# A change to a kernel

A Trainium2 kernel in raw Bass. Each change is traced through the code before it is run; then its result is given, and at the end why.

## The inputs

From the reference program:

~~~python
D_MODEL = 2048
BATCH = 1
SEQ = 256
DEPTH = 1
DEC_BATCH = 1
DEC_SEQ = 32
PAST_LEN = 256
CHUNK = 64
Q_BLOCK = 128
ROPE_THETA = 500000.0
EPS = 1e-6
A_HEADS = 8
A_KV_HEADS = 2
A_HEAD_DIM = 128
A_ROT = A_HEAD_DIM // 4
A_WIDTH = A_HEADS * A_HEAD_DIM
IDX_HEADS = 16
IDX_DIM = 64
IDX_ROT = IDX_DIM // 4
TOPK_MAX = 256
B_HEADS = 8
Q_LORA = 512
KV_LORA = 512
NOPE_DIM = 128
ROPE_DIM = 64
V_DIM = 128
B_WIDTH = B_HEADS * V_DIM
SPLIT_SIZES = (A_WIDTH, A_KV_HEADS * A_HEAD_DIM, A_KV_HEADS * A_HEAD_DIM, A_WIDTH,
               IDX_HEADS * IDX_DIM, IDX_DIM, IDX_HEADS,
               Q_LORA, KV_LORA, ROPE_DIM, B_WIDTH, 2 * D_MODEL)
PROJ_WIDTH = sum(SPLIT_SIZES)
kernel_name = 'dsa_mla_gated_hybrid_stream_step'
_drawn_inputs = setup_inputs
def setup_inputs(seed: int = 0) -> dict:
    key = jax.random.key(seed)
    ks = jax.random.split(key, 20)
    f32 = jnp.float32
    nrm = lambda k, shape, s: jax.random.normal(k, shape, f32) * s
    return {
        'x_prompt': nrm(ks[0], (BATCH, SEQ, D_MODEL), 1.0),
        'x_sample': nrm(ks[1], (DEC_BATCH, DEC_SEQ, D_MODEL), 1.0),
        'cache_a_k': nrm(ks[2], (DEPTH, DEC_BATCH, PAST_LEN, A_KV_HEADS, A_HEAD_DIM), 1.0),
        'cache_a_v': nrm(ks[3], (DEPTH, DEC_BATCH, PAST_LEN, A_KV_HEADS, A_HEAD_DIM), 1.0),
        'cache_idx_k': nrm(ks[4], (DEPTH, DEC_BATCH, PAST_LEN, IDX_DIM), 1.0),
        'cache_mla_ckv': nrm(ks[5], (DEPTH, DEC_BATCH, PAST_LEN, KV_LORA), 1.0),
        'cache_mla_krope': nrm(ks[6], (DEPTH, DEC_BATCH, PAST_LEN, ROPE_DIM), 1.0),
        'norm_g': 1.0 + nrm(ks[7], (DEPTH, D_MODEL), 0.01),
        'w_in': nrm(ks[8], (DEPTH, D_MODEL, PROJ_WIDTH), D_MODEL ** -0.5),
        'w_uq': nrm(ks[9], (DEPTH, Q_LORA, B_HEADS, NOPE_DIM + ROPE_DIM), Q_LORA ** -0.5),
        'q_norm_g': 1.0 + nrm(ks[10], (DEPTH, Q_LORA), 0.01),
        'kv_norm_g': 1.0 + nrm(ks[11], (DEPTH, KV_LORA), 0.01),
        'w_uk': nrm(ks[12], (DEPTH, KV_LORA, B_HEADS, NOPE_DIM), KV_LORA ** -0.5),
        'w_uv': nrm(ks[13], (DEPTH, KV_LORA, B_HEADS, V_DIM), KV_LORA ** -0.5),
        'w_o_a': nrm(ks[14], (DEPTH, A_WIDTH, D_MODEL), A_WIDTH ** -0.5),
        'w_o_b': nrm(ks[15], (DEPTH, B_WIDTH, D_MODEL), B_WIDTH ** -0.5),
        'w_out': nrm(ks[16], (DEPTH, D_MODEL, D_MODEL), D_MODEL ** -0.5),
        'final_g': 1.0 + nrm(ks[17], (D_MODEL,), 0.01),
    }
def setup_inputs(seed=0):
    import zlib
    import numpy as np
    out = dict(_drawn_inputs(seed))
    spreads = {}
    factors = {'cache_mla_krope': 3.687,
     'norm_g': 5.558,
     'q_norm_g': 8.0,
     'kv_norm_g': 5.511,
     'final_g': 5.651}
    for name, (base, spread) in spreads.items():
        noise = np.random.default_rng([zlib.crc32(name.encode()), seed]).standard_normal(out[name].shape)
        drawn = base * np.exp(spread * noise) if base else spread * noise
        out[name] = __import__('jax').numpy.asarray(drawn.astype(out[name].dtype))
    for name, factor in factors.items():
        out[name] = (out[name] * factor).astype(out[name].dtype)
    return out
~~~

## The kernel

This version passes the check below. Parts that the changes do not touch are left out, as marked.

~~~python
from contextlib import ExitStack
import numpy as np
import concourse.bass as bass
from concourse import mybir
F32 = mybir.dt.float32
F32R = mybir.dt.float32r
ALU = mybir.AluOpType
ACT = mybir.ActivationFunctionType
AX_X = mybir.AxisListType.X
P = 128
D_MODEL = 2048
SEQ, DEC, PAST = 256, 32, 256
NTOK = DEC + SEQ
NKEY = PAST + NTOK
# ... lines 15 to 21 left out
LORA = 512
KD = D_MODEL // P
KL = LORA // P
KH = KD // 2
# ... lines 26 to 29 left out
A_SCALE = A_DIM ** -0.5
B_SCALE = (NOPE + ROPE) ** -0.5
COL_AQ, COL_AK, COL_AV, COL_AGATE, COL_IQ, COL_IK, COL_IW, COL_CQ, COL_CKV, COL_KR, COL_BGATE, COL_MG, PROJ = (
    0, 1024, 1280, 1536, 2560, 3584, 3648, 3664, 4176, 4688, 4752, 5776, 9872)
TOK = [(SEQ, DEC), (0, P), (P, P)]
NEW = PAST
PROMPT = PAST + DEC
ORDERED = [(PAST + DEC, 0, SEQ), (PAST, SEQ, DEC)]
ASKED = slice(CHUNK, NTOK)
QUARTER = KD // 4
PARTS = [(0, 2), (2, 2), (4, 2), (6, 2), (8, 4), (12, 4)]
WARM = 10
# ... lines 42 to 47 stand in the diff
STEP_FILL_A = 2 * G_FILL_A
STEP_UQ = 2 * G_FILL_B
STEP_UKT = STEP_UQ + 4
STEP_UK = STEP_UKT + 2
STEP_UV = STEP_UK + 2
STEP_FILL_B = STEP_UV + 2
LATE = STEP_FILL_B - STEP_UQ
STEP_UVR = STEP_FILL_B + 8
STEP_MG = STEP_UVR + 2
STEP_GATE = STEP_MG + 16
STEP_Y = STEP_GATE + 16
STEP_OUT = STEP_Y + 16
# ... lines 60 to 62 left out
def pieces_done(q):
    return 5 if q in (2 * STEP_UK, 2 * STEP_MG) else 1
# ... lines 65 to 68 left out
def piece_cols(q):
    if STEP_UQ <= q // 2 < STEP_UKT:
        return slice(768 * (q % 2), 768 * (q % 2) + 768)
    return slice(1024 * (q % 2), 1024 * (q % 2) + 1024)
def small_cols(k, n):
    first = 1024 * (k % KH // QUARTER) + P * (k % QUARTER)
    return slice(first, first + P * n)
# ... lines 76 to 78 left out
class Tally:
    def __init__(self, sem):
        self.sem, self.n, self.it, self.per = sem, 0, None, 0
    def add(self, ins):
        ins.then_inc(self.sem, 1)
# ... lines 84 to 88 left out
        self.it, self.per, self.start = it, per, self.n
    def leave(self, turns):
        assert self.n - self.start == self.per, (self.n - self.start, self.per)
# ... lines 92 to 102 left out
def filling(turn, units, filled):
    left = FILLING - filled
    return range(filled + turn * left // (units + 1), filled + (turn + 1) * left // (units + 1)) if turn >= 0 else ()
# ... lines 106 to 109 left out
UK_BANKS = (0, 2, 3, 1)
# ... lines 111 to 117 left out
    run = len(IDX_UNITS) // 4
# ... lines 119 to 125 left out
def hybrid_layer(nc, d):
# ... lines 127 to 134 left out
    w_out = rows(d["w_out"], KD)
    ctx = ExitStack()
    with ctx:
        def sem(name):
            return ctx.enter_context(nc.semaphore(name))
        def at(name, shape, offset, dtype=F32):
            t = nc.alloc_sbuf_tensor_at(name, shape, dtype, offset=offset)
            end = offset + 4 * int(np.prod(shape[1:]))
            assert end <= nc.sbuf_usable_end, (name, end)
            return t, end
        def row(start, *parts):
            made = []
            for name, shape, *dtype in parts:
                t, start = at(name, shape, start, *dtype)
                start = -(-start // 32) * 32
                made.append(t)
            return (*made, start)
        (norm_g, x_hi, x_lo, small_t, raw, w_hi, w_lo, ident, ones, rope_tab, lora_g, small_u, x_rstd, o_base) = row(
            -(-nc.sbuf_base // 64) * 64,
            ("norm_g_sb", [P, KD]), ("x_hi", [P, KD, NTOK], F32R), ("x_lo", [P, KD, NTOK], F32R), ("small_t", [P, 16]),
            ("raw", [P, RAW, 2048]),
            ("w_hi", [P, 2, 2048], F32R), ("w_lo", [P, 2, 2048], F32R), ("ident_sb", [P, P]), ("ones", [P, P]),
            ("rope_sb", [P, 6, NTOK]), ("lora_g", [P, 2, KL]), ("small_u", [P, 12]),
            ("x_rstd", [P, 1, NTOK]))
        ss, var, root, rstd = (small_t[:, 4 * i:4 * i + 4] for i in range(4))
        mx, neg_mx, sum_p, inv_p = (small_u[:, 3 * i:3 * i + 3] for i in range(4))
        o_t, arena = at("o_t", [P, 16, NTOK], o_base)
        z_stage, z_shuf, z_cos, sq_z, lat_var, lat_r, _ = row(
# ... lines 163 to 168 stand in the diff
        kr_t, _ = at("kr_t", [P, 2, NKEY], arena)
        x_t, _ = at("x_t", [P, KD, NTOK], at_y)
        x_sq, x_ss, x_var, x_root, w_iw, w_iwg, d_end = row(at_x, ("x_sq", [P, KD, NTOK]), ("x_ss", [P, NTOK]), ("x_var", [P, NTOK]),
                                               ("x_root", [P, NTOK]), ("w_iw", [P, KD, IDX_HEADS]),
                                               ("w_iwg", [P, KD, 32]))
        assert d_end <= at_y
        probs_a, probs_ta, aq_t, ka_t, va_past, kv_tok, work, at_l = row(
            at_y, ("probs_a", [P, AHEAD + 2, PAST + DEC]), ("probs_ta", [P, 2, 3, P]),
            ("aq_t", [P, 8, NTOK]), ("ka_t", [P, A_KV, NKEY]), ("va_past", [P, 2, 256]), ("kv_tok", [P, 3, 512]),
            ("work", [P, 3, PAST + DEC]))
        cq_hi, cq_lo, ckv_tok, iw_tok, top8, iw_four, sel, _ = row(
            at_l, ("cq_hi", [P, KL, NTOK], F32R), ("cq_lo", [P, KL, NTOK], F32R), ("ckv_tok", [P, 3, LORA]),
            ("iw_tok", [P, 3, IDX_HEADS]), ("top8", [P, 2, 8]), ("iw_four", [P, 4]),
            ("sel", [P, IDX_HEADS]))
        ckv_past, score, s_end = row(at_y, ("ckv_past", [P, KL, PAST]), ("score", [P, 3, PAST + DEC]))
        relu_ring, _ = at("relu_ring", [P, 4, 512], at_l)
        iq_t, _ = at("iq_t", [P, 8, NTOK], at_f)
        lora_z, _ = at("lora_z", [P, 2, KL, NTOK], at_f)
        ik_t, ik_z, kr_swap, iw_q, _ = row(at_x, ("ik_t", [P, NKEY]), ("ik_z", [P, NTOK]), ("kr_swap", [P, NTOK]),
                                           ("iw_q", [P, NTOK]))
        ckv_hi, ckv_lo, _ = row(at_x, ("ckv_hi", [P, KL, NKEY], F32R), ("ckv_lo", [P, KL, NKEY], F32R))
        probs_b, probs_tb, p_end = row(at_x, ("probs_b", [P, AHEAD + 1, PAST + DEC]), ("probs_tb", [P, 2, 3, P]))
        assert p_end <= at_f - 32 * NTOK
# ... lines 192 to 194 left out
        vb, v_end = at("vb", [P, 2, 1024], at_v)
        qr_swap, at_q = at("qr_swap", [P, 4, NTOK], at_v)
        q_abs, q_end = at("q_abs", [P, 2, LORA], at_q)
        assert max(v_end, q_end) <= at_l
        qa_hi, qa_lo, o_abs, a_end = row(at_l, ("qa_hi", [P, 2, KL, P], F32R), ("qa_lo", [P, 2, KL, P], F32R),
                                         ("o_abs", [P, 2, P]))
        o_lat, _ = at("o_lat", [P, 2, KL, P], at_l)
        assert a_end <= at_l + 32 * NTOK
        ckv_old, _ = at("ckv_old", [P, 2, LORA], at_l + 32 * NTOK + 4 * LORA)
        merge_g, _ = at("merge_g", [P, 32, NTOK], at_f - 32 * NTOK)
# ... lines 205 to 208 left out
        h_tok, _ = at("h_tok", [P, 3, D_MODEL], at_f - 32 * NTOK)
        final_g, h_sum, h_sq, h_ss, _ = row(
            at_y + 64 * NTOK, ("final_g_sb", [P, D_MODEL]), ("h_sum", [P, 2, 3, 512]), ("h_sq", [P, 512]),
            ("h_ss", [P, 3, 5]))
        m_s, _ = at("m_s", [P, KD, DEC], arena)
        ps = ctx.enter_context(nc.psum_tensor("ps", [P, 8, 512], F32))
        small = ps[:, 4, 0:NTOK]
        def pair(n):
            return ps[:, 2 * (n % 2):2 * (n % 2) + 2, 0:NTOK]
        def tokens_of(group):
            return ASKED if G_IQ <= group < G_AK else slice(0, NTOK)
        def z_slot(group):
# ... lines 221 to 226 stand in the diff
        small_landed = [sem(f"small_landed{i}") for i in range(len(PARTS))]
        hi_begun, lo_begun = sem("hi_begun"), sem("lo_begun")
        halves_cleared = sem("halves_cleared")
        rope_landed, lora_g_landed = sem("rope_landed"), sem("lora_g_landed")
        consts_landed, past_landed, va_landed = sem("consts_landed"), sem("past_landed"), sem("va_landed")
        ckv_past_landed, res_landed, fg_landed = sem("ckv_past_landed"), sem("res_landed"), sem("fg_landed")
        xsq_done, xss_done, xsum_ready, xvar_done, xroot_done = (
            sem(n) for n in ("xsq_done", "xss_done", "xsum_ready", "xvar_done", "xroot_done"))
        xhi_done, xlo_done = sem("xhi_done"), sem("xlo_done")
        small_copied, roped, tr_ready, tr_copied = (sem(n) for n in ("small_copied", "roped", "tr_ready", "tr_copied"))
        idx_ready, relu_done, idx_added = sem("idx_ready"), sem("relu_done"), sem("idx_added")
        sq_done, sumsq_ready, lat_var_done, lat_root_done, lat_normed = (
            sem(n) for n in ("sq_done", "sumsq_ready", "lat_var_done", "lat_root_done", "lat_normed"))
        lat_hi, lat_lo, past_lat_hi, past_lat_lo, tok_ready, tok_copied = (
            sem(n) for n in ("lat_hi", "lat_lo", "past_lat_hi", "past_lat_lo", "tok_ready",
                             "tok_copied"))
        h_weighted, h_rstd, h_ready_act = sem("h_weighted"), sem("h_rstd"), sem("h_ready_act")
        h_ready_pool = sem("h_ready_pool")
        ones_set, h_cleared, gate_mixed = sem("ones_set"), sem("h_cleared"), sem("gate_mixed")
        scores_ready, scores_read, neg_ready, p_ready, pn_ready = (
            sem(n) for n in ("scores_ready", "scores_read", "neg_ready", "p_ready", "pn_ready"))
        pt_ready, pt_copied, o_ready, o_copied = (sem(n) for n in ("pt_ready", "pt_copied", "o_ready", "o_copied"))
        uq_ready, uq_copied, q_roped = sem("uq_ready"), sem("uq_copied"), sem("q_roped")
        qabs_ready, qabs_copied, qat_ready, qa_hi_done, qa_lo_done = (
            sem(n) for n in ("qabs_ready", "qabs_copied", "qat_ready", "qa_hi_done", "qa_lo_done"))
        ckv_old_landed, oabs_ready, oabs_copied, oabs_turned = (
            sem(n) for n in ("ckv_old_landed", "oabs_ready", "oabs_copied", "oabs_turned"))
        uk_ready, uk_copied, uv_ready, uv_copied = (sem(n) for n in ("uk_ready", "uk_copied", "uv_ready", "uv_copied"))
        gate_ready, gate_used, gated_hi_done, gated_lo_done = (
            sem(n) for n in ("gate_ready", "gate_used", "gated_hi_done", "gated_lo_done"))
        y_read, m_done, merge_done = sem("y_read"), sem("m_done"), sem("merge_done")
        raw_read, rows_ready, h_added, h_squared, h_ready = (
            sem(n) for n in ("raw_read", "rows_ready", "h_added", "h_squared", "h_ready"))
        h_var_done, h_root_done = sem("h_var_done"), sem("h_root_done")
        pads_cleared, probs_padded, sq_added = sem("pads_cleared"), sem("probs_padded"), sem("sq_added")
        quarters_moved, unasked_cleared = sem("quarters_moved"), sem("unasked_cleared")
        iw_landed, iw_cleared, iw_weighted, iw_ready, first_landed = (
            sem(n) for n in ("iw_landed", "iw_cleared", "iw_weighted", "iw_ready", "first_landed"))
        ident_landed, idx_out = sem("ident_landed"), sem("idx_out")
        cos_done, selected, masks_copied = sem("cos_done"), sem("selected"), sem("masks_copied")
        dve_self = sem("dve_self")
        kv_out, ckv_out, y_out = sem("kv_out"), sem("ckv_out"), sem("y_out")
# ... lines 269 to 274 stand in the diff
                dst = raw[:, k0 // KH, small_cols(k0, n)].rearrange("p (k n) -> p k n", k=n)
                sp.dma_start(dst, d["w_small"][:, k0:k0 + n, :]).then_inc(small_landed[i], 16)
                sp.dma_start(x_t[:, k0:k0 + n, :], d["x_t"][:, k0:k0 + n, :]).then_inc(x_landed[i], 16)
            def load(step, src, it=0, part=slice(0, 2048)):
                if step - RAW in DIRECT and isinstance(it, int):
# ... lines 280 to 287 stand in the diff
                with sp.Fori(0, turns) as it:
                    for j in range(4):
                        load(steps_of(group) + j, w_in[:, KH * (j % 2):KH * (j % 2) + KH,
                                                       bass.ds(it * 512 + (col + 256 * (j // 2)), 256)], it)
            for j in range(8):
                col = COL_IQ + 256 * (j // 2)
                if j < 2:
                    sp.wait_ge(x_landed[len(PARTS) - 3 + j], 16)
                if j == 0:
                    for p, done in enumerate((first_landed, raw_landed[2])):
                        dst = raw[:, 2, 1024 * p:1024 * p + 1024].rearrange("p (k n) -> p k n", k=PIECE)
                        sp.dma_start(dst, w_in[:, PIECE * p:PIECE * p + PIECE, col:col + 256]).then_inc(done, 16)
                    continue
                load(steps_of(G_IQ) + j, w_in[:, KH * (j % 2):KH * (j % 2) + KH, col:col + 256])
            for j in range(4):
                col = COL_AK + 256 * (j // 2)
                load(STEP_AK + j, w_in[:, KH * (j % 2):KH * (j % 2) + KH, col:col + 256])
# ... lines 305 to 307 left out
            for j in range(4):
                load(STEP_UQ + j, w_uq[:, :, 384 * j:384 * j + 384], part=slice(0, 4 * 384))
            for j in range(2):
                load(STEP_UKT + j, d["w_ukt"][:, 4 * j:4 * j + 4, :])
            for j in range(2):
                load(STEP_UK + j, w_uk[:, :, 512 * j:512 * j + 512])
            for j in range(2):
                load(STEP_UV + j, w_uv[:, :, 512 * j:512 * j + 512])
            load_w_in(G_FILL_B, 2, COL_MG + P * merge_tile(G_FILL_B))
            for j in range(2):
                load(STEP_UVR + j, w_uv[:, :, 512 * j:512 * j + 512])
            for j in range(4):
                col = COL_MG + P * merge_tile(G_MG) + 256 * (j // 2)
                load(STEP_MG + j, w_in[:, KH * (j % 2):KH * (j % 2) + KH, col:col + 256])
            load_w_in(G_MG + 2, 3, COL_MG + P * merge_tile(G_MG + 2))
            load_w_in(G_GATE, 2, COL_AGATE)
            load_w_in(G_GATE + 4, 2, COL_BGATE)
            with sp.Fori(0, 4) as it:
                for j in range(4):
# ... lines 327 to 333 stand in the diff
                (t0, n) = TOK[tt]
                if by_act:
                    sp.wait_ge(h_ready_act, count)
                elif count == 0:
                    sp.wait_ge(h_ready_pool, 1)
                else:
                    sp.wait_ge(h_ready, count)
                cols = slice(part * D_MODEL // parts, (part + 1) * D_MODEL // parts)
                dst = d["y_sample"] if tt == 0 else d["y_prompt"][t0:t0 + n, :]
                sp.dma_start(dst[:, cols], h_tok[0:n, tt, cols]).then_inc(y_out, 16)
            sp.wait_ge(y_out, 8 * 16)
        @block.gpsimd
        def _(pool):
# ... lines 347 to 424 left out
            pool.wait_ge(lat_normed, 2 * KL)
# ... lines 426 to 441 left out
        def _(pe):
            def three(out, hi, lo, x_h, x_l, first, last):
                nc.tensor.matmul(out, hi, x_h, start=first, stop=False)
                nc.tensor.matmul(out, hi, x_l, start=False, stop=False)
                return nc.tensor.matmul(out, lo, x_h, start=False, stop=last)
            def weights(step, k):
                cols = 1536 if STEP_UQ <= step < STEP_UKT else 2048
                return [w[:, step % 2, 0:cols].rearrange("p (k n) -> p k n", k=k) for w in (w_hi, w_lo)]
            def tile_part(step, group, half, m, ks, x_h, x_l):
                hi, lo = weights(step, KH)
                cols, t = slice(m * P, (m + 1) * P), tokens_of(group)
                for k in ks:
                    last = three(pair(group)[:, m, t], hi[:, k, cols], lo[:, k, cols], x_h[:, KH * half + k, t],
                                 x_l[:, KH * half + k, t], half == 0 and k == 0, half == 1 and k == KH - 1)
                return last
            def half_group(step, group, half, x_h, x_l, it=0, between=None):
                for p in range(2):
                    if p and between:
                        between()
                    pe.wait_ge(lo_done, 2 * (step + RAW * it) + p + 1)
                    ks = range(PIECE * p, PIECE * p + PIECE)
                    tile_part(step, group, half, 0, ks, x_h, x_l)
                    tile_part(step, group, half, 1, ks, x_h, x_l).then_inc(step_done, 1)
            def fill(first_group, part):
                for i in part:
# ... lines 467 to 472 left out
                    if i % KH == 0:
                        pe.wait_ge(lo_done, 2 * steps_of(group) + piece + 1)
                    last = tile_part(steps_of(group) + half, group, half, m, [PIECE * p + k], x_hi, x_lo)
                    if i % KH == KH - 1:
                        last.then_inc(step_done, 1)
# ... lines 478 to 499 left out
            for k in range(KD):
# ... lines 501 to 505 left out
                elif k in (2, QUARTER + 2, KH, KH + QUARTER):
                    pe.wait_ge(lo_done, k // QUARTER + 1)
                pe.wait_ge(xlo_done, k + 1)
                hi, lo = (w[:, half, small_cols(k, 1)] for w in (w_hi, w_lo))
                last = three(small, hi, lo, x_hi[:, k, :], x_lo[:, k, :], k == 0, k == KD - 1)
                if k % QUARTER == QUARTER - 1:
                    last.then_inc(step_done, 1)
# ... lines 513 to 527 left out
            for i in range(IDX_PIECES):
# ... lines 529 to 534 left out
                for u in units_after(i)[::2]:
# ... lines 536 to 539 left out
                    for j, h in enumerate(heads):
                        for odd in range(2):
                            rows64 = slice(64 * odd, 64 * odd + 64)
# ... lines 543 to 568 left out
            pe.wait_ge(lat_normed, 2 * KL)
            pe.wait_ge(past_lat_lo, 2)
            for k in range(KL):
                last = nc.tensor.transpose(ps[0:DEC, 4, k * P:(k + 1) * P], lora_z[:, 1, k, SEQ:NTOK], ident[:])
            last.then_inc(tok_ready, 1)
            def scores(u):
# ... lines 575 to 578 left out
                if branch == "B" and kind == 0:
                    for k in range(KL):
                        three(ps[:, bank, 0:nk], qa_hi[:, h, k, :], qa_lo[:, h, k, :], ckv_hi[:, k, 0:nk], ckv_lo[:, k, 0:nk],
# ... lines 582 to 603 left out
            def values(u):
# ... lines 605 to 612 left out
                if branch == "B" and kind == 0:
                    for k in range(KL):
                        cols = slice(k * P, (k + 1) * P)
# ... lines 616 to 649 left out
            for j in range(4):
                step = STEP_UQ + j
                pe.wait_ge(lo_done, 2 * step + 2)
                hi, lo = weights(step, KL)
                for i in range(3):
# ... lines 655 to 659 left out
                    for k in range(KL):
                        cols = slice(i * P, (i + 1) * P)
                        last = three(ps[:, (n + 2) % 4, 0:NTOK], hi[:, k, cols], lo[:, k, cols], cq_hi[:, k, :], cq_lo[:, k, :], k == 0, k == KL - 1)
                    last.then_inc(uq_ready, 1)
            pe.wait_ge(uq_copied, 11)
            for j in range(2):
                step = STEP_UKT + j
                pe.wait_ge(raw_landed[step % RAW], landed(step))
                turned = raw[:, step % RAW, :].rearrange("p (h n) -> p h n", h=4)
# ... lines 669 to 672 left out
            def turn_q_abs():
                pe.wait_ge(qabs_copied, 2)
                for j in range(2):
                    for k in range(KL):
                        last = nc.tensor.transpose(ps[:, 6 + j, k * P:(k + 1) * P], q_abs[:, j, k * P:(k + 1) * P], ident[:])
                    last.then_inc(qat_ready, 1)
            prompt = slice(PROMPT, PROMPT + SEQ)
            for h in range(B_HEADS):
                step = STEP_UK + h // 4
                if h % 4 == 0:
                    pe.wait_ge(lo_done, 2 * step + 2)
                if h == 3:
                    pe.wait_ge(uq_copied, 12)
                elif h >= 4:
                    pe.wait_ge(uk_copied, h - 3)
                hi, lo = weights(step, KL)
                cols = slice((h % 4) * P, (h % 4 + 1) * P)
                for k in range(KL):
                    last = three(ps[:, UK_BANKS[h % 4], 0:SEQ], hi[:, k, cols], lo[:, k, cols], ckv_hi[:, k, prompt],
                                 ckv_lo[:, k, prompt], k == 0, k == KL - 1)
                last.then_inc(uk_ready, 1)
                if h == 1:
                    turn_q_abs()
            for n in range(4):
                step, w = STEP_UV + n // 2, n % 2
                if w == 0:
                    pe.wait_ge(lo_done, 2 * step + 2)
# ... lines 700 to 710 stand in the diff
            pe.wait_ge(ckv_old_landed, 16)
            attention(N_A, len(UNITS), G_FILL_B, 0)
            for j in range(2):
                step = STEP_UVR + j
                pe.wait_ge(raw_landed[step % RAW], landed(step))
                raw_uv = raw[:, step % RAW, :].rearrange("p (k n) -> p k n", k=KL)
                for k in range(KL):
                    for i in range(4):
                        last = nc.tensor.matmul(ps[DEC * i:DEC * i + DEC, 4 + j, 0:P], o_lat[:, j, k, DEC * i:DEC * i + DEC],
                                                raw_uv[:, k, P * i:P * i + P], start=k == 0, stop=k == KL - 1)
                        if k == i == 0:
                            last.then_inc(step_done, 2)
# ... lines 723 to 729 left out
            def branch_out(step, group, b, it=0):
                if isinstance(it, int) and group == 0:
# ... lines 732 to 734 left out
                hi, lo = weights(step, KH)
                for p in range(2):
                    pe.wait_ge(lo_done, 2 * (step + RAW * it) + p + 1)
                    for m in range(2):
                        for k in range(PIECE * p, PIECE * p + PIECE):
                            cols = slice(m * P, (m + 1) * P)
                            last = three(ps[:, 2 - 2 * b + m, 0:NTOK], hi[:, k, cols], lo[:, k, cols],
                                         og_hi[:, 8 * b + k, :], og_lo[:, 8 * b + k, :], k == 0, k == KH - 1)
                    last.then_inc(step_done, 1)
# ... lines 744 to 750 left out
            def half_rows_out(b, s, p, tt, cols, bank, first, clears=True):
                step, (t0, n) = STEP_OUT + 4 * b + s, TOK[tt]
                hi, lo = (w[:, :, cols] for w in weights(step, 4))
                out = ps[:, bank, first:first + 256]
                for i in (2 * p, 2 * p + 1):
                    k = 4 * s + i
                    nc.tensor.matmul(out, m_hi[:, k, t0:t0 + n], hi[:, i, :], start=clears and k == 0, stop=False,
                                     skip_group_check=True)
                    nc.tensor.matmul(out, m_hi[:, k, t0:t0 + n], lo[:, i, :], start=False, stop=False,
                                     skip_group_check=True)
                    last = nc.tensor.matmul(out, m_lo[:, k, t0:t0 + n], hi[:, i, :], start=False, stop=k == KD - 1,
                                            skip_group_check=True)
                return last
            def rows_out(b, s, p, tt):
# ... lines 765 to 775 stand in the diff
                last.then_inc(raw_read, 1)
            for b in range(4):
                if b >= 2:
                    pe.wait_ge(h_added, 3 * (b - 1))
# ... lines 780 to 787 stand in the diff
                        if s == 3 and p == 1:
                            last.then_inc(rows_ready, 1)
                        if b == 3:
                            half_rows_out(b, s, p, 2, *LAST_HALVES[0], 0)
                            last = half_rows_out(b, s, p, 2, *LAST_HALVES[1], 0)
# ... lines 793 to 799 stand in the diff
                        pe.wait_ge(lo_done, 2 * (STEP_OUT + 12 + s) + p + 1)
                        last = rows_out(3, s, p, 1) if part is None else half_rows_out(3, s, p, 2, *part, 0)
                last.then_inc(rows_ready, 1)
        @block.scalar
        def _(act):
            def piece_hi(q, it=0):
# ... lines 806 to 815 stand in the diff
            def to_stage(group):
                act.wait_ge(step_done, 2 * steps_of(group) + 4)
                if group == G_SMALL:
                    nc.scalar.copy(z_stage[:, 0, 0, :], small)
                    nc.scalar.copy(z_stage[0:ROPE, 0, 1, :], small[ROPE:2 * ROPE, :]).then_inc(pair_read, 1)
                    return
                if group == G_AQ:
                    act.wait_ge(pair_read, G_AQ)
                if group >= G_AQ:
                    act.wait_ge(stage_used, max(rotated_before(group) - 1, G_AK + 1))
                elif group >= G_IQ + 3:
                    act.wait_ge(stage_used, group - 3)
                t = tokens_of(group)
                nc.scalar.copy(z_slot(group)[:, :, t], pair(group)[:, :, t]).then_inc(pair_read, 1)
# ... lines 830 to 833 left out
            for i, (k0, n) in enumerate(PARTS):
                cols = small_cols(k0, n)
                act.wait_ge(small_landed[i], 16)
                nc.scalar.copy(w_hi[:, k0 // KH, cols], raw[:, k0 // KH, cols])\
                    .then_inc(hi_begun if i in (0, 2) else hi_done, 1)
# ... lines 839 to 844 left out
            for half in range(2):
                split_hi(2 + half)
                ks = slice(KH * half, KH * half + KH)
                nc.scalar.activation(x_sq[:, ks, :], x_t[:, ks, :], ACT.Square).then_inc(xsq_done, 1)
            to_stage(G_SMALL)
            for g in range(G_IQ, G_AK):
                for p in range(4):
# ... lines 852 to 857 left out
                    if g == G_IQ + 1 and p == 1:
                        for a, b in ((0, 32), (32, 0)):
                            nc.scalar.copy(kr_swap[a:a + 32, :], z_stage[b:b + 32, 0, 1, :]).then_inc(small_copied, 1)
# ... lines 861 to 881 left out
            for g in range(G_CQ, G_AQ):
# ... lines 883 to 885 left out
                if g == G_CQ + 1:
                    act.wait_ge(idx_added, len(IDX_UNITS))
                    for c in range(1, 4):
                        nc.scalar.copy(relu_ring[0:DEC, c, 0:PAST + DEC], score[DEC * c:DEC * c + DEC, 0, :])                            .then_inc(quarters_moved, 1)
                b = (g - G_CQ) // 2
                if g == G_CQ + 1:
                    for tt, (_, n) in enumerate(TOK):
                        act.wait_ge(tr_ready, 2 + tt)
                        nc.scalar.copy(kv_tok[0:n, tt, 256:512], ps[0:n, 4 + tt, 0:256]).then_inc(tr_copied, 1)
                if g == G_CQ + 2:
# ... lines 896 to 898 left out
                    for c in range(2):
                        cols = slice(2 * c, 2 * c + 2)
                        nc.scalar.copy(ckv_hi[:, cols, 0:PAST], ckv_past[:, cols, :]).then_inc(past_lat_hi, 1)
# ... lines 902 to 906 left out
            for g in range(G_AQ, G_FILL_A):
                split_hi(2 * g + 2)
                if g == G_FILL_A - 1:
                    act.wait_ge(lat_normed, 2 * KL)
                    nc.scalar.copy(cq_hi[:], lora_z[:, 0, :, :]).then_inc(lat_hi, 1)
                    for to, t0, n in ORDERED:
                        last = nc.scalar.copy(ckv_hi[:, :, to:to + n], lora_z[:, 1, :, t0:t0 + n])
# ... lines 914 to 922 left out
            nc.scalar.copy(ckv_tok[0:DEC, 0, :], ps[0:DEC, 4, :]).then_inc(tok_copied, 1)
# ... lines 924 to 936 left out
            def copy_turned(u):
# ... lines 938 to 943 left out
                last = nc.scalar.copy(probs_t[:, u % 2, 0:full, :],
                                      ps[:, 6, 0:full * P].rearrange("p (j q) -> p j q", j=full))
                if full < len(tiles):
                    nk = tiles[full][1]
                    last = nc.scalar.copy(probs_t[0:nk, u % 2, full, :], ps[0:nk, 6, full * P:(full + 1) * P])
# ... lines 949 to 962 left out
            def attention(first, end, group, filled):
                def part(turn):
                    return filling(turn, end - first, filled)
# ... lines 966 to 973 left out
                for turn in range(end - first - 1, end - first + 1):
                    next_hi(group, part(turn))
                for turn in range(end - first - 3, end - first + 1):
                    tanh_of(group, part(turn))
# ... lines 978 to 981 left out
            for j in range(4):
                for i in range(2):
                    n = 3 * j + i
                    act.wait_ge(uq_ready, n + 1)
                    nc.scalar.copy(qn_t[:, 2 * j + i, :], ps[:, (n + 2) % 4, 0:NTOK]).then_inc(uq_copied, 1)
                bank = (3 * j + 4) % 4
                act.wait_ge(uq_ready, 3 * j + 3)
                nc.scalar.sem_inc(step_done, 2)
# ... lines 990 to 993 left out
                nc.scalar.copy(qr_z[:, j, :], ps[:, bank, 0:NTOK])
                for a, b in ((0, 32), (32, 0), (64, 96), (96, 64)):
                    last = nc.scalar.copy(qr_swap[a:a + 32, j, :], ps[b:b + 32, bank, 0:NTOK])
                last.then_inc(uq_copied, 1)
            split_hi(STEP_UK + 1)
            for h in range(B_HEADS):
                act.wait_ge(uk_ready, h + 1)
                nc.scalar.copy(kb_t[:, h, :], ps[:, UK_BANKS[h % 4], 0:SEQ]).then_inc(uk_copied, 1)
                if h == 1:
                    for j in range(2):
                        act.wait_ge(qat_ready, j + 1)
                        nc.scalar.copy(qa_hi[:, j, :, :], ps[:, 6 + j, :].rearrange("p (k q) -> p k q", k=KL))\
                            .then_inc(qa_hi_done, 1)
                if h % 4 == 3:
                    nc.scalar.sem_inc(step_done, 6 if h == 3 else 2)
                    split_hi(STEP_UV + h // 4)
            for half in range(2):
                act.wait_ge(uv_ready, 2 * half + 2)
                nc.scalar.sem_inc(step_done, 2)
# ... lines 1013 to 1025 left out
            def gate_tanh(group, it=0):
                act.wait_ge(pair_read, group + 1 + 2 * it)
                if not (isinstance(it, int) and group < G_GATE + 2):
# ... lines 1029 to 1031 left out
            def gated_hi(group, it=0):
                act.wait_ge(gate_used, group - G_GATE + 1 + 2 * it)
                nc.scalar.copy(og_hi[:, bass.ds(it * 4 + 2 * (group - G_GATE), 2), :], gate_x[:, group % 2, :, :])\
# ... lines 1035 to 1068 left out
            def normalise_out(tt, part, parts):
                n, cols = TOK[tt][1], slice(part * D_MODEL // parts, (part + 1) * D_MODEL // parts)
                nc.scalar.activation(h_tok[0:n, tt, cols], h_tok[0:n, tt, cols], ACT.Copy,
                                     scale=rstd[0:n, tt:tt + 1]).then_inc(h_ready_act, 1)
            for half in range(2):
                split_hi(STEP_OUT + half)
            nc.scalar.activation(root[:, 3:4], ones[:, 0:1], ACT.Sqrt)
            for n in range(2, 16):
                split_hi(STEP_OUT + n)
# ... lines 1078 to 1082 left out
            root_of(slice(0, 2), 1)
            normalise_out(1, 0, 2)
            normalise_out(0, 0, 2)
            for half in range(2):
                act.wait_ge(h_added, 12 + half)
                act.wait_ge(h_squared, 11 + half)
                cols = slice(256 * half, 256 * half + 256)
                nc.scalar.activation(h_sq[:, cols], h_sum[:, 1, 2, cols], ACT.Square,
                                     accum_out=h_ss[:, 2, 3 + half:4 + half]).then_inc(h_squared, 1)
            root_of(slice(2, 3), 2)
            for part in (1, 3):
                normalise_out(2, part, 4)
        @block.vector
        def _(dve):
            own = Tally(dve_self)
            def settled(ins):
                dve.wait_ge(dve_self, own.add(ins))
# ... lines 1100 to 1106 stand in the diff
                for p in range(2):
                    piece_lo(2 * step + p, it)
            def refine(r, v, t):
                settled(nc.vector.tensor_tensor(t, r, r, ALU.mult))
                settled(nc.vector.tensor_tensor(t, t, v, ALU.mult))
                settled(nc.vector.tensor_scalar(t, t, -0.5, 1.5, ALU.mult, ALU.add))
                settled(nc.vector.tensor_tensor(r, r, t, ALU.mult))
            dve.wait_ge(consts_landed, 16)
            for i, (k0, n) in enumerate(PARTS):
                half, cols = k0 // KH, small_cols(k0, n)
                if i in (0, 2):
                    dve.wait_ge(hi_begun, i // 2 + 1)
                else:
                    dve.wait_ge(hi_done, k0 // QUARTER + 1)
                nc.vector.tensor_tensor(w_lo[:, half, cols], raw[:, half, cols], w_hi[:, half, cols].bitcast(F32),
                                        ALU.subtract).then_inc(lo_begun if i in (0, 2) else lo_done, 1)
# ... lines 1123 to 1127 left out
            def halve(first, n):
                a, b = slice(first, first + n), slice(first + n, first + 2 * n)
# ... lines 1130 to 1158 left out
            def table(i, like, t=slice(0, NTOK)):
                return rope_tab[:, i:i + 1, t].broadcast_to(like)
            def scaled(dst, src, group, it=0):
                dve.wait_ge(step_done, 2 * (steps_of(group) + 2 + RAW * it))
                if isinstance(it, int) and group in (G_AV, G_FILL_A):
# ... lines 1164 to 1207 left out
            for i in range(IDX_PIECES):
# ... lines 1209 to 1211 left out
                if i == 4:
                    rotate(G_AK, [(ka_t[:, :, to:to + n], slice(t0, t0 + n)) for to, t0, n in ORDERED], 0, SWAP_16)
# ... lines 1214 to 1266 left out
            for i in range(2, STEP_FILL_A - STEP_CQ):
# ... lines 1268 to 1279 left out
                if g >= G_AQ and half == 1:
                    rotate(g, [(aq_t[:, 2 * (g - G_AQ):2 * (g - G_AQ) + 2, :], slice(0, NTOK))], 0, SWAP_16)
                if g == G_CQ + 3 and half == 0:
                    for b in range(2):
                        dve.wait_ge(past_lat_hi, b + 1)
                        cols = slice(2 * b, 2 * b + 2)
                        nc.vector.tensor_tensor(ckv_lo[:, cols, 0:PAST], ckv_past[:, cols, :], ckv_hi[:, cols, 0:PAST].bitcast(F32), ALU.subtract).then_inc(past_lat_lo, 1)
# ... lines 1287 to 1289 left out
                if g == G_AQ + 2:
# ... lines 1291 to 1293 left out
                    for k in range(KL):
# ... lines 1295 to 1297 left out
            dve.wait_ge(lat_normed, 2 * KL)
# ... lines 1299 to 1303 left out
            def ckv_low():
                dve.wait_ge(lat_hi, 2)
                for to, t0, n in ORDERED:
                    last = nc.vector.tensor_tensor(ckv_lo[:, :, to:to + n], lora_z[:, 1, :, t0:t0 + n],
                                                   ckv_hi[:, :, to:to + n].bitcast(F32), ALU.subtract)
# ... lines 1309 to 1336 left out
            def copy_out(u):
# ... lines 1338 to 1342 left out
                if branch == "B" and kind == 0:
                    ins = nc.vector.tensor_copy(o_lat[:, h, :, :], ps[:, 7, :].rearrange("p (k q) -> p k q", k=KL))
                elif kind == 0:
# ... lines 1346 to 1359 left out
            def attention(first, end, group, filled, begun, late):
# ... lines 1361 to 1374 left out
                for turn in range(end - first - 2, end - first + 1):
                    if turn == end - first:
                        copy_out(end - 1)
                    after(group, filling(turn, end - first, filled))
# ... lines 1379 to 1387 left out
            for j in range(2):
                dve.wait_ge(qa_hi_done, j + 1)
                nc.vector.tensor_tensor(qa_lo[:, j, :, :], ps[:, 6 + j, :].rearrange("p (k q) -> p k q", k=KL),
# ... lines 1391 to 1399 left out
            for n in range(4):
                dve.wait_ge(uv_ready, n + 1)
                nc.vector.tensor_copy(vb[:, n % 2, 512 * (n // 2):512 * (n // 2) + 512], ps[:, UK_BANKS[n], :])\
# ... lines 1403 to 1457 left out
            def merge_a(j, it=0):
                dve.wait_ge(step_done, 2 * (STEP_Y + 2 * j + 1 + RAW * it))
# ... lines 1460 to 1462 left out
            def merge_b(j, it=0):
                dve.wait_ge(step_done, 2 * (STEP_Y + 2 * j + 2 + RAW * it))
# ... lines 1465 to 1482 left out
                for j in range(2, 4):
                    split_lo(STEP_Y + 2 * j, it)
                    merge_b(j - 1, it)
                    split_lo(STEP_Y + 2 * j + 1, it)
                    merge_a(j, it)
            own.leave(3)
            split_lo(STEP_OUT)
            merge_b(7)
            split_lo(STEP_OUT + 1)
            def add_rows(b, tt):
                cols, n, bank = slice(512 * b, 512 * b + 512), TOK[tt][1], OUT_BANKS[b % 2][tt]
                h = h_sum[0:n, b % 2, tt, :]
# ... lines 1495 to 1501 stand in the diff
                            in1=h if i else h_tok[0:n, 0, cols], op0=ALU.mult, op1=ALU.add)
                        if i < 3:
                            settled(last)
                else:
                    if tt == 1:
                        dve.wait_ge(rows_ready, b + 1)
                    else:
                        dve.wait_ge(step_done, 2 * (STEP_OUT + 4 * b + 4))
                    last = nc.vector.scalar_tensor_tensor(out=h, in0=ps[:, bank, :], scalar=0.25, in1=h_tok[:, tt, cols],
                                                          op0=ALU.mult, op1=ALU.add)
                last.then_inc(h_added, 1)
                dve.wait_ge(h_added, 3 * b + tt + 1)
# ... lines 1514 to 1524 left out
            def normalise_out(tt, part, parts):
                n, cols = TOK[tt][1], slice(part * D_MODEL // parts, (part + 1) * D_MODEL // parts)
# ... lines 1527 to 1529 left out
            for n in range(2, 16):
                split_lo(STEP_OUT + n)
# ... lines 1532 to 1539 left out
            rstd_of(slice(0, 2), 11, 1)
            normalise_out(1, 1, 2)
            dve.wait_ge(h_squared, 9)
            for half in range(2):
                cols = slice(1536 + 256 * half, 1792 + 256 * half)
# ... lines 1545 to 1582 left out
OUTPUTS = [("y_prompt", (SEQ, D_MODEL)), ("y_sample", (DEC, D_MODEL)), ("new_a_v_prompt", (SEQ, 256)),
           ("new_a_v_sample", (DEC, 256)), ("new_a_k", (P, A_KV, NTOK)), ("new_idx_k", (IDX_DIM, NTOK)),
           ("new_ckv", (P, KL, NTOK)), ("new_krope", (ROPE, NTOK))]
SHAPES = {"new_a_k": (A_KV, A_DIM), "new_a_v": (A_KV, A_DIM), "new_idx_k": (IDX_DIM,), "new_ckv": (LORA,),
          "new_krope": (ROPE,)}
def kernel(**inputs):
    import concourse.bacc as bacc
    from concourse.bass_utils import run_bass_kernel_spmd
    flat = {
# ... lines 1592 to 1595 left out
        "w_o_b": (1024, D_MODEL), "w_out": (D_MODEL, D_MODEL), "final_g": (D_MODEL,)}
# ... lines 1597 to 1614 left out
    arrays["in_ckv_t"] = np.ascontiguousarray(arrays["in_cache_mla_ckv"].T.reshape(KL, P, PAST).transpose(1, 0, 2))
# ... lines 1616 to 1636 left out
~~~

## The check

Each version is built for the chip and then run in the instruction-level simulator with its race detector on. The run must end, and the outputs must be finite and agree with the reference within bounds. A version can fail by a data race, a semaphore race, a deadlock, NaN or inf, wrong values, a read of memory that it has not written, or a refusal by the build. The simulator fills memory that was never written with NaN and refuses most reads of bytes that still belong to an earlier tile.

## Change 1, to the kernel above

~~~diff
--- before.py
+++ after.py
@@ -42,6 +42,7 @@
 OUT_BANKS = ((4, 5, 6), (0, 1, 7))
 LAST_HALVES = ((slice(0, 256), 7), (slice(256, 512), 2))
 RAW = 4
+RAW_OUT = 6
 G_SMALL, G_IQ, G_AK, G_AV, G_CQ, G_AQ, G_FILL_A, G_FILL_B, G_MG, G_GATE, G_END = 0, 1, 5, 6, 7, 11, 15, 19, 23, 31, 39
 STEP_AK = 2 * G_AK
 STEP_CQ = 2 * G_CQ
@@ -163,6 +164,8 @@
             o_base, ("z_stage", [P, 2, 2, NTOK]), ("z_shuf", [P, 2, NTOK]), ("z_cos", [P, 2, NTOK]),
             ("sq_z", [P, KL, NTOK]), ("lat_var", [P, 2, NTOK]), ("lat_r", [P, 2, NTOK]))
         og_lo, _ = at("og_lo", [P, 16, NTOK], o_base, F32R)
+        raw_more, more_end = at("raw_more", [P, RAW_OUT - RAW, 2048], o_base)
+        assert more_end <= arena
         at_x = arena + 8 * NKEY
         at_f = at_x + 32 * NKEY
         at_y = at_f + 32 * NTOK
@@ -221,6 +224,7 @@
             slot = group % 4 if group < G_AK else group % 2
             return z_stage[:, slot, :, :] if slot < 2 else sq_z[:, 2 * slot - 4:2 * slot - 2, :]
         raw_landed = [sem(f"raw_landed{i}") for i in range(RAW)]
+        more_landed = [sem(f"more_landed{i}") for i in range(RAW_OUT - RAW)]
         hi_done, lo_done, step_done = sem("hi_done"), sem("lo_done"), sem("step_done")
         pair_read, stage_used = sem("pair_read"), sem("stage_used")
         x_landed = [sem(f"x_landed{i}") for i in range(len(PARTS))]
@@ -269,6 +273,14 @@
         block = ctx.enter_context(nc.Block())
         def landed(step, it=0):
             return 16 * (step // RAW + 1) - (16 if step % RAW < 2 else 0) + 16 * it
+        def raw_of(step):
+            slot = (step - STEP_OUT) % RAW_OUT if isinstance(step, int) and step >= STEP_OUT else step % RAW
+            return raw[:, slot, :] if slot < RAW else raw_more[:, slot - RAW, :]
+        def landing(step):
+            turn, slot = divmod(step - STEP_OUT, RAW_OUT) if step >= STEP_OUT else (0, step % RAW)
+            if slot >= RAW:
+                return more_landed[slot - RAW], 16 * (turn + 1)
+            return raw_landed[slot], landed(STEP_OUT + slot if step >= STEP_OUT else step, turn)
         @block.sync
         def _(sp):
             for i, (k0, n) in enumerate(PARTS):
@@ -280,8 +292,6 @@
                     sp.wait_ge(qabs_ready if step < STEP_FILL_B else oabs_ready, step % 2 + 1)
                 elif step >= RAW:
                     sp.wait_ge(lo_done, 2 * (step - RAW + 1 + RAW * it))
-                if step >= STEP_OUT + RAW:
-                    sp.wait_ge(raw_read, (step - RAW - STEP_OUT) // 2 + 1)
                 dst = raw[:, step % RAW, part].rearrange("p (k n) -> p k n", k=src.shape[1])
                 sp.dma_start(dst, src).then_inc(raw_landed[step % RAW], 16)
             def load_w_in(group, turns, col):
@@ -327,7 +337,16 @@
                     w = (w_oa, w_ob)[j % 2]
                     load(STEP_Y + j, w[:, :, bass.ds(it * 512 + 256 * (j // 2), 256)], it)
             for n in range(16):
-                load(STEP_OUT + n, w_out[:, 4 * (n % 4):4 * (n % 4) + 4, 512 * (n // 4):512 * (n // 4) + 512])
+                if n < RAW:
+                    sp.wait_ge(lo_done, 2 * (STEP_OUT + n - RAW + 1))
+                elif n < RAW_OUT:
+                    sp.wait_ge(step_done, 2 * STEP_OUT)
+                else:
+                    sp.wait_ge(lo_done, 2 * (STEP_OUT + n - RAW_OUT + 1))
+                    sp.wait_ge(raw_read, (n - RAW_OUT) // 4 + 1)
+                sp.dma_start(raw_of(STEP_OUT + n).rearrange("p (k n) -> p k n", k=4),
+                             w_out[:, 4 * (n % 4):4 * (n % 4) + 4, 512 * (n // 4):512 * (n // 4) + 512])\
+                    .then_inc(landing(STEP_OUT + n)[0], 16)
             for tt, part, parts, by_act, count in ((1, 0, 2, True, 1), (1, 1, 2, False, 1), (0, 0, 2, True, 2),
                                                    (2, 0, 4, False, 2), (2, 1, 4, True, 3),
                                                    (2, 2, 4, False, 3), (2, 3, 4, True, 4), (0, 1, 2, False, 0)):
@@ -700,11 +719,15 @@
                 pe.wait_ge(uk_copied, 5 + n)
                 hi, lo = weights(step, KL)
                 keys = slice(PROMPT + P * w, PROMPT + P * w + P)
-                out = ps[:, UK_BANKS[n], :]
-                for k in range(KL):
-                    nc.tensor.matmul(out, ckv_hi[:, k, keys], hi[:, k, :], start=k == 0, stop=False)
-                    nc.tensor.matmul(out, ckv_hi[:, k, keys], lo[:, k, :], start=False, stop=False)
-                    last = nc.tensor.matmul(out, ckv_lo[:, k, keys], hi[:, k, :], start=False, stop=k == KL - 1)
+                for cols in (slice(0, 256), slice(256, 512)):
+                    out = ps[:, UK_BANKS[n], cols]
+                    for k in range(KL):
+                        nc.tensor.matmul(out, ckv_hi[:, k, keys], hi[:, k, cols], start=k == 0 and cols.start == 0,
+                                         stop=False, skip_group_check=True)
+                        nc.tensor.matmul(out, ckv_hi[:, k, keys], lo[:, k, cols], start=False, stop=False,
+                                         skip_group_check=True)
+                        last = nc.tensor.matmul(out, ckv_lo[:, k, keys], hi[:, k, cols], start=False, stop=k == KL - 1,
+                                                skip_group_check=True)
                 last.then_inc(uv_ready, 1)
             pe.wait_ge(q_roped, 1)
             pe.wait_ge(qa_lo_done, 2)
@@ -765,11 +788,11 @@
                 bank = OUT_BANKS[b % 2][tt]
                 half_rows_out(b, s, p, tt, slice(0, 256), bank, 0)
                 return half_rows_out(b, s, p, tt, slice(256, 512), bank, 256, clears=False)
-            def sample_out(b, steps):
-                for s in steps:
+            def sample_out(b):
+                for s in range(4):
                     step = STEP_OUT + 4 * b + s
-                    pe.wait_ge(raw_landed[step % RAW], landed(step))
-                    w = raw[:, step % RAW, :].rearrange("p (k n) -> p k n", k=4)
+                    pe.wait_ge(*landing(step))
+                    w = raw_of(step).rearrange("p (k n) -> p k n", k=4)
                     for i in range(4):
                         last = nc.tensor.matmul(ps[DEC * i:DEC * i + DEC, OUT_BANKS[b % 2][0], :], m_s[:, 4 * s + i, :],
                                                 w[:, i, :], start=s == 0, stop=s == 3)
@@ -780,8 +803,8 @@
                 for s in range(2 if b == 3 else 4):
                     if b == 0:
                         pe.wait_ge(m_done, 2 * s + 2)
-                    if s % 2:
-                        sample_out(b, (s - 1, s))
+                    if s == 3:
+                        sample_out(b)
                     for p in range(2):
                         pe.wait_ge(lo_done, 2 * (STEP_OUT + 4 * b + s) + p + 1)
                         last = rows_out(b, s, p, 1)
@@ -793,7 +816,7 @@
                         else:
                             last = rows_out(b, s, p, 2)
                         last.then_inc(step_done, 1)
-            sample_out(3, (2, 3))
+            sample_out(3)
             for part in (None, *LAST_HALVES):
                 for s in (2, 3):
                     for p in range(2):
@@ -806,10 +829,12 @@
                 step, cols = q // 2, piece_cols(q)
                 if isinstance(it, int) and q == 4:
                     act.wait_ge(first_landed, 16)
+                elif step >= STEP_OUT:
+                    act.wait_ge(*landing(step))
                 else:
                     act.wait_ge(raw_landed[step % RAW], landed(step, it))
                 act.wait_ge(step_done, freed_by(q) + 2 * RAW * it)
-                nc.scalar.copy(w_hi[:, step % 2, cols], raw[:, step % RAW, cols]).then_inc(hi_done, pieces_done(q))
+                nc.scalar.copy(w_hi[:, step % 2, cols], raw_of(step)[:, cols]).then_inc(hi_done, pieces_done(q))
             def split_hi(step, it=0):
                 for p in range(2):
                     piece_hi(2 * step + p, it)
@@ -1100,7 +1125,7 @@
             def piece_lo(q, it=0):
                 step, cols = q // 2, piece_cols(q)
                 dve.wait_ge(hi_done, q + 1 + 2 * RAW * it)
-                nc.vector.tensor_tensor(w_lo[:, step % 2, cols], raw[:, step % RAW, cols],
+                nc.vector.tensor_tensor(w_lo[:, step % 2, cols], raw_of(step)[:, cols],
                                         w_hi[:, step % 2, cols].bitcast(F32), ALU.subtract)\
                     .then_inc(lo_done, pieces_done(q))
             def split_lo(step, it=0):
@@ -1495,7 +1520,7 @@
                 if b >= 2:
                     dve.wait_ge(h_squared, 3 * (b - 2) + tt + 1)
                 if tt == 0:
-                    dve.wait_ge(raw_read, 2 * b + 2)
+                    dve.wait_ge(raw_read, b + 1)
                     for i in range(4):
                         last = nc.vector.scalar_tensor_tensor(
                             out=h, in0=ps[DEC * i:DEC * i + DEC, bank, :], scalar=0.25,
~~~

### Trace

1. Hunks in order.
- `RAW_OUT = 6`: ring depth for the w_out steps.
- `raw_more`: two more raw buffers of 2048 fp32 at `o_base`.
- `more_landed`: two new semaphores.
- `raw_of` and `landing`: new maps from step to buffer and from step to semaphore with count.
- `load`: loses its `raw_read` wait.
- w_out loop: 16 explicit DMAs with new waits.
- UV matmuls: split into two 256-column halves of one bank, `UK_BANKS[n]`.
- `sample_out`: one call per b, four steps each.
- Its call sites: `if s == 3`, and `sample_out(3)`.
- `piece_hi` and `piece_lo`: read `raw_of(step)`, the first with a `landing` wait.
- `add_rows`: waits `raw_read` at `b + 1`.

2. Step numbers. `G_FILL_A` = 15 and `G_FILL_B` = 19, so STEP_UQ = 38, UKT = 42, UK = 44, UV = 46, FILL_B = 48, UVR = 56, MG = 58, GATE = 74, Y = 90, OUT = 106. 106 % 4 = 2, so STEP_OUT is not a multiple of RAW. The branch-output steps are 90 to 105, loaded by `load(STEP_Y + j, ..., it)` into `raw[:, step % RAW, part]`. With `it` moving by RAW steps, the slot does not change over turns: j = 0 uses slot 2, j = 1 slot 3, j = 2 slot 0, j = 3 slot 1. The last turn (it = 3) has step 102 in slot 2, 103 in slot 3, 104 in slot 0 and 105 in slot 1.

3. Space. `raw_more` takes 2 * 2048 * 4 = 16384 bytes per partition from `o_base`. `o_t` there takes 16 * 288 * 4 = 18432 bytes and ends at `arena`. `assert more_end <= arena` holds with 2048 bytes left, and no buffer moves.

4. Who else lives at `o_base` when n = 4 and 5 load? `og_lo` covers the same bytes and PE reads it in `branch_out`. The wait is `sp.wait_ge(step_done, 2 * STEP_OUT)`, that is 212. Each branch step raises `step_done` twice on its matmuls, and step 105 brings it to 2 * 106 = 212. TensorE matmuls complete in program order (the Trainium skill, on TensorE), so `og_lo` is free by then. Closed by that wait, which also follows the DVE work that wrote the operand.

5. Landing counts. For n = 0, `landing(106)` gives turn 0, slot 0, `raw_landed[0]` and `landed(106)` = 16 * 27 = 432. Slot 0's former load, step 104, has 16 * 27 - 16 = 416, so one more load gives 432. For n = 1, `landed(107)` = 432 against 416 for step 105. For n = 2, `landed(108)` = 448 - 16 = 432 against 16 * 26 = 416 for step 102. For n = 3, `landed(109)` = 432 against 416 for step 103. For n = 6, slot 0 again, 448; n = 12 gives 464. Slots 4 and 5 count 16, 32. The final counts agree.

6. Do the waits for n < RAW free the slot that is written? The line is `sp.wait_ge(lo_done, 2 * (STEP_OUT + n - RAW + 1))`, which says that step 102 + n has been split. That was right for a slot of `step % RAW`, where n = 0 went to slot 2. Now `raw_of(106)` takes `(106 - 106) % 6` = 0.
- n = 0: waits 2 * 103 = 206, step 102 split. It writes slot 0, whose holder is step 104; that needs 2 * 105 = 210.
- n = 1: waits 208, step 103 split. It writes slot 1, whose holder is step 105; that needs 212.
- n = 2: waits 210; slot 2 held step 102, needs 206. Safe.
- n = 3: waits 212; slot 3 held step 103, needs 208. Safe.

7. Does anything else hold n = 0 back? SP's queue has before it the DMA of step 104, which waited for `lo_done` of step 100 (202), and of step 105, which waited for 204. Neither is awaited by SP after issue. ACT's `piece_hi(208)` reads raw slot 0 after hi of steps 102 and 103, and DVE's `piece_lo` of step 104 comes after the increment that takes `lo_done` to 206. So the DMA into slot 0 may start while step 104's words are still to be read. Nor is it ordered after step 104's own write: the Trainium skill's DMA page says that two DMAs through one queue are not ordered in completion and that the completion semaphore is the only order. So there is both a write after write and a write against two pending readers, on every schedule, since the DVE reads of step 104 only start after the count that releases n = 0. The same holds for n = 1 against step 105.

8. Side effect on the semaphore. Both the DMA of step 104 and that of n = 0 raise `raw_landed[0]`, and ACT's wait for 416 is not known to have passed when the second is issued. Mixed increments could meet that wait. This is a semaphore race of the same origin. The conflicting bytes are written before the second DMA's increments arrive, so the data conflict is met earlier.

9. Later trips. For n = 6, `lo_done` 2 * 107 = 214 covers step 106 in slot 0, and `raw_read` ≥ 1 covers `sample_out(0)`, which reads n = 0 to 3. For n = 9, slot 3 held n = 3 and `raw_read` is still 1. For n = 10, slot 4 held n = 4, and (10 - 6) // 4 + 1 = 2 covers `sample_out(1)`. For n = 15, slot 3 held n = 9, and the count is 3, covering `sample_out(2)`. These are right.

10. Deadlock? `sample_out(1)` wants n = 4 to 7; n = 6 and 7 want `raw_read` 1, raised by `sample_out(0)`, earlier in PE order. `sample_out(3)` wants n = 14 and 15, which want 3, raised by `sample_out(2)`. For b = 3 the loop runs s = 0, 1 and never meets `s == 3`, so `sample_out(3)` is called once. Four `raw_read` increments in all; `add_rows` waits for `b + 1` of them. No cycle in the printed lines.

11. UV halves. The first matmul has `start` true on columns 0 to 255 and, by the Trainium skill's PSUM page, clears the written-bits of the whole bank. The second half starts with `start=False` and finds its bits clear, so it overwrites and then accumulates. `last.then_inc(uv_ready, 1)` still comes after both halves. Sums are the same.

12. Weighing. The ring of six was restarted at slot 0 while the four-deep ring stands at slot 2 for STEP_OUT, and the waits for n = 0 and 1 name the wrong former holder. The DMA into raw slot 0 is unordered with step 104's load and its readers. This comes before any wrong value could reach an output, and ahead of the semaphore mix on `raw_landed[0]`. The forecast is a data race in SBUF on `raw`, slots 0 and 1.

Verdict before the run: it fails with a data race (chance of passing: 4 in 100).

### Result

The version failed with a data race.

~~~text
RaceCondition: Single-core race (core 0)
WRITE(raw_53) without proper synchronization with prior op WRITE(raw_53) that updates raw_landed0 to 416, but this WRITE only waited on raw_landed0 >= 400. Both are SDMA packets (numbered per (queue, engine) ring, over the whole run, in the order their producers registered them): prior is packets on HWDGE queue of SP (qSPDynamicHW) engines 0,1,2,3,4,5,6,7,8,9,10,11,12,13,14,15 (#115 on engine 0); current is packets on HWDGE queue of SP (qSPDynamicHW) engines 0,1,2,3,4,5,6,7,8,9,10,11,12,13,14,15 (#117 on engine 0): same ring (engine 0), but no packet from #115 up to (not including) #117 carrie [cut]
Prior Instruction I-588 :  SP DMACopy out=[dt.float32@raw_53_set:[[8192, 128], [256, 8], [1, 256]], R64[SP_bcreg0_lo:SP_bcreg0_hi]] in=[dt.float32@in_w_o_a_set:R[SP_tmp_586][[2048, 128], [262144, 8], [1, 256]], R64[SP_bcreg0_lo:SP_bcreg0_hi]] queue=qSPDynamicHW mode=Copy oob_is_err=True cce_op=AluOpType.bypass single_packet=False ant_dge_precooked=True  update:S[raw_landed0]+=16
Current Instruction I-598 :  SP DMACopy wait:S[lo_done]>=206 out=[dt.float32@raw_53_set:[[8192, 128], [512, 4], [1, 512]]] in=[dt.float32@in_w_out_set:[[2048, 128], [262144, 4], [1, 512]]] queue=qSPDynamicHW mode=Copy oob_is_err=True cce_op=AluOpType.bypass single_packet=False ant_dge_precooked=True  update:S[raw_landed0]+=16
~~~

## Trying a fix

Steps 6 and 7 found it. I-588 is the load of step 104 (`raw_landed0` to 416); I-598 is n = 0, waiting `lo_done` >= 206, where 210 is due. The message is cut after "carrie". n = 1 needs 212, so the wait must name each slot's real holder.

~~~diff
--- before.py
+++ after.py
@@ -339,5 +339,5 @@
             for n in range(16):
                 if n < RAW:
-                    sp.wait_ge(lo_done, 2 * (STEP_OUT + n - RAW + 1))
+                    sp.wait_ge(lo_done, 2 * (STEP_OUT - RAW + (n - STEP_OUT) % RAW + 1))
                 elif n < RAW_OUT:
                     sp.wait_ge(step_done, 2 * STEP_OUT)
~~~

The waits become 210, 212, 206 and 208 for holders 104, 105, 102 and 103, so each earlier load and both its readers are finished, and the 416 waits have passed before slots 0 and 1 count again. Steps 104 and 105 need no `w_out` load, so no cycle arises. Ring positions, totals and space stay unchanged. The remaining risk is a second fault behind left-out lines, such as another user of `raw_more` or the order of `add_rows`; it weighs little. Chance of passing: 88 in 100.

The patched version passed the check.

The run confirms the four waits together: `lo_done` at 210 and 212 for n = 0 and 1, and 206 and 208 for n = 2 and 3. It does not test one of them alone, and the patched version was not run on a chip. The patch cures the fault. SP now issues n = 2 and 3 behind the waits for 210 and 212; by the code, issuing n = 2 and 3 first, each with its own wait, would also mend it.

## Why change 1 failed

A load may refill a raw slot only when it is ordered after the load and the readers of the step which last held it. For n = 0 to 3 a wait for the split of that step, or of a later one, gives that order; a wait for an earlier step alone orders neither the older load nor its readers. The rule rests on the Trainium skill's DMA page, by which a shared queue does not order two writes, together with the code. Before the change, `step % RAW` chose the slot and `step - RAW` its holder, so the two agreed.

A chip would be exposed too: by the code, DVE reads step 104's words only after the count that releases n = 0.

The trace in hindsight. Steps 6 and 7 decided it: step 6 set each wait against the holder of the new slot, and step 7 found nothing else on SP that orders the two DMAs.

The semaphore mix of step 8 was not reported. The patched version closes it, since `lo_done` at 210 and 212 follows ACT's waits for 416 on `raw_landed[0]` and `raw_landed[1]`. The patched version keeps the `og_lo` reuse, the `raw_read` counts and the split UV matmuls of steps 4, 9 and 11, and the check accepts them together. `freed_by` is left out, so how far ACT has read step 104 when the failing version releases n = 0 stays open; the DVE read does not depend on it.

To carry over. When a ring of buffers is made deeper partway through a kernel, compute for each first load which step last held the new slot, and check that the wait covers that step's load and readers; a modulus restarted at an offset that the old depth does not divide shifts the holders.
